# A change to a kernel

A Trainium2 kernel in Tile for eight cores. Each change is traced through the code before it is run; then its result is given, and at the end why.

## The inputs

From the reference program:

~~~python
D_MODEL = 1024
BATCH = 1
SEQ = 2048
DEPTH = 1
HEAD_DIM = 64
N_ATTN_HEADS = 8
N_HGRN_HEADS = 8
ATTN_WIDTH = N_ATTN_HEADS * HEAD_DIM
HGRN_WIDTH = N_HGRN_HEADS * HEAD_DIM
MIX_WIDTH = ATTN_WIDTH + HGRN_WIDTH
IN_PROJ_WIDTH = 3 * ATTN_WIDTH + 4 * HGRN_WIDTH
DILATED_CONFIGS = ((128, 1), (512, 4), (2048, 16))
ATTN_BLOCK = 128
HGRN_CHUNK = 32
N_GROUPS = 4
EXPERTS_PER_GROUP = 8
N_EXPERTS = N_GROUPS * EXPERTS_PER_GROUP
EXPERT_TOP_K = 2
D_EXPERT = 512
MOE_BLOCK = 128
EPS = 1e-6
kernel_name = "hybrid_dilated_attn_hgrn2_hmoe"
_drawn_inputs = setup_float32
def setup_float32(seed: int = 0) -> dict:
    key = jax.random.key(0)
    ks = jax.random.split(key, 16)
    f32 = jnp.float32
    nrm = lambda k, shape, scale: jax.random.normal(k, shape, f32) * scale
    L = DEPTH
    return {
        "x": jax.random.normal(ks[0], (BATCH, SEQ, D_MODEL), f32),
        "norm1_g": 1.0 + nrm(ks[1], (L, D_MODEL), 0.05),
        "w_in": nrm(ks[2], (L, D_MODEL, IN_PROJ_WIDTH), D_MODEL ** -0.5),
        "attn_norm_g": 1.0 + nrm(ks[3], (L, ATTN_WIDTH), 0.05),
        "hgrn_gamma": nrm(ks[4], (L + 1, HGRN_WIDTH), 0.1),
        "hgrn_norm_g": 1.0 + nrm(ks[5], (L, HGRN_WIDTH), 0.05),
        "w_out": nrm(ks[6], (L, MIX_WIDTH, D_MODEL), MIX_WIDTH ** -0.5),
        "norm2_g": 1.0 + nrm(ks[7], (L, D_MODEL), 0.05),
        "w_group": nrm(ks[8], (L, D_MODEL, N_GROUPS), D_MODEL ** -0.5),
        "b_group": nrm(ks[9], (L, N_GROUPS), 0.01),
        "w_router": nrm(ks[10], (L, D_MODEL, N_EXPERTS), D_MODEL ** -0.5),
        "b_router": nrm(ks[11], (L, N_EXPERTS), 0.01),
        "w_gate": nrm(ks[12], (L, N_EXPERTS, D_MODEL, D_EXPERT), D_MODEL ** -0.5),
        "w_up": nrm(ks[13], (L, N_EXPERTS, D_MODEL, D_EXPERT), D_MODEL ** -0.5),
        "w_down": nrm(ks[14], (L, N_EXPERTS, D_EXPERT, D_MODEL), D_EXPERT ** -0.5),
        "norm_f_g": 1.0 + nrm(ks[15], (D_MODEL,), 0.05),
    }
def setup_float32(seed=0):
    import zlib
    import numpy as np
    out = dict(_drawn_inputs(seed))
    spreads = {}
    factors = {'hgrn_gamma': 3.522, 'b_group': 5.21, 'b_router': 4.602}
    for name, (base, spread) in spreads.items():
        noise = np.random.default_rng([zlib.crc32(name.encode()), seed]).standard_normal(out[name].shape)
        drawn = base * np.exp(spread * noise) if base else spread * noise
        out[name] = __import__('jax').numpy.asarray(drawn.astype(out[name].dtype))
    for name, factor in factors.items():
        out[name] = (out[name] * factor).astype(out[name].dtype)
    return out
def setup_inputs():
    return {k: jnp.asarray(v).astype(jnp.bfloat16) for k, v in setup_float32(0).items()}
~~~

## The kernel

This version passes the check below. Parts that the changes do not touch are left out, as marked.

~~~python
import numpy as np
from concourse import mybir
import concourse.bass as bass
from concourse.replica_groups import get_cc_xor_peer_info
AF = mybir.ActivationFunctionType
ALU = mybir.AluOpType
AX = mybir.AxisListType
f32 = mybir.dt.float32
bf = mybir.dt.bfloat16
f16 = mybir.dt.float16
u16 = mybir.dt.uint16
u32 = mybir.dt.uint32
i32 = mybir.dt.int32
EPS = 1e-6
NEG = -1e30
DILS = (1, 4, 16)
DYN = True
def input_shard_spec():
    ax = ("core_a", "core_b", "hbm")
    return {
        "w_gate": (None, ax, None, None),
        "w_up": (None, ax, None, None),
        "w_down": (None, ax, None, None),
    }
# ... lines 25 to 32 left out
    at = ((p[:, None] // 32 == p[None, :] // 32) & (p[:, None] <= p[None, :])).astype(np.float32)
# ... lines 34 to 41 left out
def kernel(tc, ins, outs):
# ... lines 43 to 49 left out
    with contextlib.ExitStack() as es:
        cp = es.enter_context(tc.sbuf_pool(name="const", bufs=1))
        W = dict(es=es)
        S = front(tc, ins, cp, c_big, c_tab, pid, W)
        back(tc, ins, out, cp, S, W)
GRP = [list(range(8))]
def front(tc, ins, cp, c_big, c_tab, pid, W):
    nc = tc.nc
    import contextlib
    ET_ = mybir.EngineType
# ... lines 60 to 63 left out
    cst = cp.tile([128, 896], f32, name="cst")
    tab = cp.tile([128, 8], f32, name="tab")
    ident = cp.tile([128, 128], bf, name="ident")
    ident16 = cp.tile([128, 128], f16, name="ident16")
    tri = cp.tile([128, 128], bf, name="tri")
    g1 = cp.tile([128, 8], bf, name="g1")
    gam = cp.tile([128, 2], bf, name="gam")
    SB = [cp.tile([128, 16, 64], f16, name=f"SB{a}") for a in range(2)]
    RX = [cp.tile([128, 2, 8, 64], f16, name=f"RX{a}") for a in range(2)]
    nhalf = cp.tile([128, 16], f32, name="nhalf")
    epsb = W["epsb"] = cp.tile([128, 1], f32, name="epsb")
    nc.gpsimd.memset(epsb[:], EPS)
    xo = W["xo"] = cp.tile([128, 2, 1024], bf, name="xo")
    wo = W["wo"] = cp.tile([128, 8, 1024], f16, name="wo")
    wg = W["wg"] = cp.tile([128, 4, 8, 512], bf, name="wg")
    wu = W["wu"] = cp.tile([128, 4, 8, 512], bf, name="wu")
    gc = W["gc"] = cp.tile([128, 8], bf, name="gc")
    wr = W["wr"] = cp.tile([128, 8, 36], bf, name="wr")
    br = W["br"] = cp.tile([128, 36], bf, name="br")
    K = W["K"] = {}
    for n_, sh, dt_ in (("io16", [128, 16], f32), ("tok1", [128, 16], f32), ("dmy", [128, 2], f32), ("iog", [128, 32], f32),
                        ("sel", [16, 8, 128], f16), ("ones", [128, 128], bf), ("rm", [128, 4, 16], f32), ("wrh", [128, 8, 36], f16),
                        ("L", [128, 2, 40], f32), ("io16h", [128, 16], f16), ("tok1h", [128, 16], f16)):
        K[n_] = cp.tile(sh, dt_, name=n_)
    D = W["D"] = tc.dram_tile([2304, 1024], bf, name="Dacc")
    fp = es.enter_context(tc.sbuf_pool(name="front", bufs=1))
    psum = es.enter_context(tc.psum_pool(name="psf", bufs=1))
    PT = lambda shape, dt: psum.tile(shape, dt, name="pt", bufs=2)
    PP = lambda shape, dt: psum.tile(shape, dt, name="pp", bufs=2)
    X = lambda n, shape, dt: psum.tile(shape, dt, name=f"X{n % 4}")
    es.enter_context(tc.manual_schedule(engines={mybir.EngineType.SP}))
# ... lines 95 to 103 left out
    qT = fp.tile([65, 2048], bf, name="qT")
    kT = fp.tile([65, 2048], bf, name="kT")
    Fx = fp.tile([128, 1024], f32, name="Fx")
    Qx = fp.tile([128, 1024], bf, name="Qx")
    V = fp.tile([128, 3, 16, 65], bf, name="V")
    VI = fp.tile([128, 16, 64], bf, name="VI")
    G = fp.tile([128, 16, 64], bf, name="G")
    B = fp.tile([128, 3, 2, 256], bf, name="B")
    ATm = fp.tile([128, 128], bf, name="ATm")
    lbd = fp.tile([128, 1], f32, name="lbd")
    lb = fp.tile([128, 1], f32, name="lb")
    oml = fp.tile([128, 1], f32, name="oml")
    noml = fp.tile([128, 1], f32, name="noml")
    decR = fp.tile([128, 32, 32], f32, name="decR")
    rmask = decR[:].rearrange("p a b -> p (a b)").bitcast(bf)[:, 0:1024]
    one = fp.tile([128, 1], f32, name="one")
    nc.gpsimd.memset(one[:], 1.0)
    Mx = fp.tile([128, 32], f32, name="Mx")
    Mx2 = fp.tile([128, 16], f32, name="Mx2")
    z = fp.tile([128, 256], bf, name="z")
    nc.gpsimd.memset(z[:], 0.0)
    sQ = fp.tile([128, 1024], bf, name="sQ")
    qs = fp.tile([128, 1024], bf, name="qs")
    sGt = fp.tile([128, 16, 64], bf, name="sGt")
    gate = fp.tile([128, 16, 64], bf, name="gate")
    g1f = fp.tile([128, 8], f32, name="g1f")
# ... lines 130 to 132 left out
    def qsel(t, c, b):
        if c == 0:
            return t[:, 128 * b:128 * b + 128]
        if c == 1:
            r, n = b // 4, b % 4
            return t[:, 512 * n:512 * n + 512].rearrange("p (j r) -> p r j", r=4)[:, r]
        return t[:].rearrange("p (j r) -> p r j", r=16)[:, b]
    def ksel(t, c, b, nb):
        if c == 0:
            return t[:, 128 * b:128 * (b + nb)]
        if c == 1:
            r, n = b // 4, b % 4
            return t[:, 512 * n:512 * (n + nb)].rearrange("p (j r) -> p r j", r=4)[:, r]
        return t[:].rearrange("p (j r) -> p r j", r=16)[:, b]
    def pass1(c, blks, mk):
        per = 4 if c == 2 else 2
        for n0 in range(0, len(blks), per):
# ... lines 150 to 158 left out
            for b, a, bb, n in todo:
                dump = fp.tile([128, 256], bf, name="dump", bufs=2)
# ... lines 161 to 163 left out
    def PTP():
        alt[0] ^= 1
        return PT if alt[0] else PP
    def dzero(q):
        nc.sync.dma_start(out=D[256 * q:256 * q + 256].rearrange("(p a) (b f) -> p (a b) f", p=128, f=256),
                          in_=z[:].unsqueeze(1).to_broadcast([128, 8, 256]))
    hp = tc.sbuf_pool(name="hT", bufs=1, side="right")
    with hp as pa:
        w_sb = pa.tile([128, 8, 448], f16, name="w_sb")
        w_bf = pa.tile([128, 8, 448], bf, name="w_bf")
# ... lines 174 to 176 left out
        hTo = [pa.tile([128, 8, 128], f16, name=f"hTo{i}") for i in range(2)]
        hT = [pa.tile([128, 8, 8, 128], f16, name=f"hT{i}") for i in range(2)]
        ssq = pa.tile([128, 2], f32, name="ssq")
        rs = pa.tile([128, 2], f32, name="rs")
        nc.vector.tensor_copy(ident16[:], identf)
        for i in range(2):
            sq = pa.tile([128, 1024], bf, name="sq")
            xn = pa.tile([128, 1024], f16, name="xn", bufs=2)
# ... lines 185 to 214 left out
        def wload(g, src):
            for w_, n_ in ((wg, "w_gate"), (wu, "w_up")):
                nc.gpsimd.tensor_copy(w_[0:1, g, 0, 0:1], src)
                nc.scalar.dma_start(out=w_[:, g], in_=ins[n_][0, g].rearrange("(k p) f -> p k f", p=128))
        wload(0, hT[1][0:1, 0, 0, 0:1])
        es.enter_context(tc.manual_schedule(engines={ET_.PE, ET_.DVE, ET_.Activation, ET_.Pool}))
        xi = 0
        pend1 = []
        def step():
            if pend1:
                pass1(*pend1.pop(0), lambda: PT)
# ... lines 226 to 273 left out
    wd = W["wd"] = wdp.tile([128, 4, 4, 1024], bf, name="wd")
# ... lines 275 to 277 left out
    tl = f2.tile([128, 1024], f32, name="tl")
    b = f2.tile([128, 1024], f32, name="b")
    eb = f2.tile([128, 1024], f32, name="eb")
    mts = f2.tile([32, 128], bf, name="mts")
    m0 = f2.tile([128, 16], bf, name="m0")
    m1 = f2.tile([128, 4, 4], bf, name="m1")
    mm = f2.tile([128, 16], bf, name="mm")
    gcf = cp.tile([128, 8], f32, name="gcf")
# ... lines 286 to 288 left out
    dec = f2.tile([128, 32], f32, name="dec")
    Dc = f2.tile([128, 33], f32, name="Dc")
    zz = f2.tile([128, 32], f32, name="zz")
    AT = f2.tile([128, 16, 128], bf, name="AT")
    KE = qs[:].rearrange("p (a b) -> p a b", a=16)
    dSs = f2.tile([128, 64, 32], f32, name="dSs")
    Sy = f2.tile([128, 64, 32], bf, name="Sy")
    E0 = f2.tile([128, 64], bf, name="E0")
    ss = f2.tile([128, 16], f32, name="ss")
    rl = f2.tile([128, 16], f32, name="rl")
# ... lines 299 to 390 left out
    for c in (1, 0):
        cur, w = [], 0
        for b_ in range(16):
            last = (b_ == 15) if c == 0 else (b_ % 4 == 3)
            n = 128 if last else 256
            if w + 256 > 512:
                work.append((c, cur, w)); cur, w = [], 0
            cur.append((b_, w, n)); w += 256
        work.append((c, cur, 512))
    first = [True] * 4
    OT = []
    def scores(c, blks, w):
        ps = PT([128, 512], f32)
        if c == 2:
            bm = B[:, c, 1, 0:128].unsqueeze(1).to_broadcast([128, 4, 128])
            pv = ps[:].rearrange("p (a b) -> p a b", a=4)
        else:
            bm = B[:, c, 1, :].unsqueeze(1).to_broadcast([128, 2, 256])
            pv = ps[:].rearrange("p (a b) -> p a b", a=2)
        nc.tensor.matmul(pv, ident[:], bm, start=True, stop=False, skip_group_check=True)
        for (b_, o_, n) in blks:
            nc.tensor.matmul(ps[:, o_:o_ + n], ksel(kT, c, b_, 1), ksel(qT, c, b_, n // 128), start=False, stop=True, skip_group_check=True)
        P = f2.tile([128, 512], bf, name="P", bufs=3)
        wv = blks[-1][1] + blks[-1][2]
        nc.scalar.activation(P[:, 0:wv], ps[:, 0:wv], AF.Exp)
        return P
    def pv_(c, blks, w, P):
        for (b_, o_, n) in blks:
            if c == 2:
                nc.tensor.matmul(O2[b_ // 4][:, b_ % 4, :], V[:, 2, b_, :], P[:, o_:o_ + 128], start=True, stop=True, skip_group_check=True)
            elif c == 1:
                r, nn = b_ // 4, b_ % 4
                for q in range(n // 128):
                    nc.tensor.matmul(OT[nn + q][:].rearrange("p (j r) -> p r j", r=4)[:, r], V[:, 1, b_, :], P[:, o_ + 128 * q:o_ + 128 * q + 128],
                                     start=first[nn + q], stop=False, skip_group_check=True)
                    first[nn + q] = False
            else:
                t0 = 128 * b_
                if t0 // 512 == (t0 + n - 1) // 512:
                    nc.tensor.matmul(OT[t0 // 512][:, t0 % 512:t0 % 512 + n], V[:, 0, b_, :], P[:, o_:o_ + n], start=False, stop=b_ == 15, skip_group_check=True)
                else:
                    for q in range(2):
                        t1 = t0 + 128 * q
                        nc.tensor.matmul(OT[t1 // 512][:, t1 % 512:t1 % 512 + 128], V[:, 0, b_, :], P[:, o_ + 128 * q:o_ + 128 * q + 128], start=False, stop=True, skip_group_check=True)
    dSf = dSs[:].rearrange("p a b -> p (a b)")
    osb, osq = dSf[:, 0:1024], dSf[:, 1024:2048]
    def hgrn_out():
        O = [PP([128, 8, 64], f32) for h in range(2)]
        for i in range(16):
            hf = i // 8
            hs = slice(64 * hf, 64 * hf + 64)
            m = i % 8
            nc.tensor.matmul(O[hf][:, m, :], AT[:, i, :], VI[:, i, :], start=m == 0, stop=False, skip_group_check=True)
            if hf:
                nc.tensor.matmul(O[hf][:, m, :], q_in2[hs, 128 * m:128 * m + 128], E0[hs, :], start=False, stop=False, skip_group_check=True)
            for k in range(4):
                cc = 128 * m + 32 * k
                if m == 0 and k == 0:
                    continue
                nc.tensor.matmul(O[hf][32 * k:32 * k + 32, m, :], q_in[hs, cc:cc + 32], Sy[hs, :, 4 * m + k - 1],
                                 start=False, stop=m == 7, skip_group_check=True, tile_position=(64 * hf, 32 * k))
        return O
    def wdload(e):
        nc.gpsimd.tensor_copy(wd[0:1, e, 0, 0:1], nhalf[0:1, 0:1])
        nc.sync.dma_start(out=wd[:, e], in_=ins["w_down"][0, e].rearrange("(k p) f -> p k f", p=128))
    def hgrn_norm(O):
        for hf in range(2):
            cs = slice(512 * hf, 512 * hf + 512)
            nc.scalar.activation(osq[:, cs], O[hf][:].rearrange("p a b -> p (a b)"), AF.Square)
            nc.vector.tensor_reduce(ss[:, 8 * hf:8 * hf + 8], osq[:, cs].rearrange("p (a b) -> p a b", b=64), axis=AX.X, op=ALU.add)
            nc.vector.tensor_tensor(osb[:, cs].rearrange("p (a b) -> p a b", b=64), O[hf][:], gate[:, 8 * hf:8 * hf + 8, :], op=ALU.mult)
    def hgrn_send():
        nc.scalar.activation(ss[:], ss[:], AF.Ln, scale=1.0 / 64, bias=epsb[:])
        nc.scalar.activation(ss[:], ss[:], AF.Exp, scale=-0.5)
        for hf in range(2):
            cs = slice(512 * hf, 512 * hf + 512)
            nc.vector.tensor_tensor(SB[1][:, 8 * hf:8 * hf + 8], osb[:, cs].rearrange("p (a b) -> p a b", b=64),
                                    ss[:, 8 * hf:8 * hf + 8].unsqueeze(2).to_broadcast([128, 8, 64]), op=ALU.mult)
        cc.remote_dma_broadcast_einops(RX[1][:], SB[1][:], remote_sem=cc.sems[0], rearrange="R p (i S) f -> S p i R f")
        wdload(3)
        cc.wait_inc(cc.sems[0], 16, acquire=[RX[1][:]])
    def send(i):
        cc.remote_dma_broadcast_einops(RX[0][:, i], SB[0][:, 8 * i:8 * i + 8], remote_sem=cc.sems[1 + i], rearrange="R p S f -> S p R f")
        if i == 0:
            wdload(1)
        cc.wait_inc(cc.sems[1 + i], 16, acquire=[RX[0][:, i]])
    def fin_a(g):
        OTs = tl[0:65, 512 * (g % 2):512 * (g % 2) + 512]
        nc.vector.tensor_tensor(OTs, OT[g][:], O2h[g // 2][0:65, 512 * (g % 2):512 * (g % 2) + 512], op=ALU.add)
    def fin_b(g):
        OTs = tl[0:65, 512 * (g % 2):512 * (g % 2) + 512]
        pt = PP([128, 4, 65], f32)
        for j in range(4):
            nc.tensor.transpose(pt[:, j, :], OTs[:, 128 * j:128 * j + 128], cst[0:65, 512:577])
        nc.vector.reciprocal(rl[:, 4 * g:4 * g + 4], pt[:, :, 64])
        nc.vector.tensor_tensor(SB[0][:, 4 * g:4 * g + 4, :], pt[:, :, 0:64], rl[:, 4 * g:4 * g + 4].unsqueeze(2).to_broadcast([128, 4, 64]), op=ALU.mult)
    xh = W["xh"] = wd[:, 0].rearrange("p a f -> p (a f)").bitcast(f32).rearrange("p (i f) -> p i f", i=2)
    mxh = SB[1][:].rearrange("p a b -> p (a b)").rearrange("p (i k t) -> p i k t", i=2, k=4)
    def hmix(i):
        pt = PP([128, 4, 128], f16)
        for k in range(4):
            nc.tensor.transpose(pt[:, k, :], RX[1][:, i, 2 * k:2 * k + 2, :].rearrange("p a b -> p (a b)"), ident16[:])
        nc.vector.tensor_copy(mxh[:, i], pt[:])
    def hproj(i, hf, mk=PP):
        cs = slice(512 * hf, 512 * hf + 512)
        po = mk([128, 512], f32)
        for k in range(4):
            nc.tensor.matmul(po[:], mxh[:, i, k, :], wo[:, 4 + k, cs], start=k == 0, stop=k == 3)
        nc.vector.tensor_tensor(xh[:, i, cs], po[:], xo[:, i, cs], op=ALU.add)
    LOOK, HG = 2, 5
    HQ = {}
    ccx = tc.collective(replica_groups=GRP, shared_outs=[RX[1][:], RX[0][:]], sems=3)
    cc = ccx.__enter__()
    Ps = {}
    for n in range(len(work) + LOOK):
        if n < len(work):
            Ps[n] = scores(*work[n])
# ... lines 508 to 517 left out
        if m < 4:
            for h in range(2):
                nc.scalar.copy(O2h[h][0:65].rearrange("p (j r) -> p r j", r=16)[:, 4 * m:4 * m + 4], O2[m][:, :, 64 * h:64 * h + 64])
            if m == 3:
                OT.extend(X(b_, [65, 512], f32) for b_ in range(4))
        m0_ = m - 12
        if m0_ >= 1 and m0_ % 2 == 1:
            fin_a(m0_ // 2)
        if m0_ >= 2 and m0_ % 2 == 0:
            fin_b(m0_ // 2 - 1)
            if m0_ == 4:
                send(0)
        for f_ in HQ.get(n, ()):
            f_()
    fin_b(3)
    send(1)
    hmix(0)
    hproj(0, 0)
    hproj(0, 1)
    hmix(1)
    W["hproj"] = hproj
    ccx.__exit__(None, None, None)
    es.close()
    return dict(SB=SB, RX=RX, cst=cst, tab=tab, ident=ident, ident16=ident16, identf=identf, tri=tri, nhalf=nhalf)
def back(tc, ins, out, cp, S, W):
    nc = tc.nc
    import contextlib
    es = contextlib.ExitStack()
    bp = es.enter_context(tc.sbuf_pool(name="back", bufs=1))
    ident, ident16, tri, tab, nhalf, SB = S["ident"], S["ident16"], S["tri"], S["tab"], S["nhalf"], S["SB"]
    wd = W["wd"]
    g2 = bp.tile([128, 1024], bf, name="g2")
    gf = bp.tile([128, 1024], bf, name="gf")
    x2 = bp.tile([128, 2, 1024], f32, name="x2")
    RY1 = bp.tile([128, 8, 1024], bf, name="RY1")
    st = bp.tile([128, 16], f32, name="st")
    K = W["K"]
    io16, tok1, dmy, iog, sel, ones, rm, io16h, tok1h = (K[n_] for n_ in ("io16", "tok1", "dmy", "iog", "sel", "ones", "rm", "io16h", "tok1h"))
    hd = tc.dram_tile([2048, 1024], f16, name="hd")
    info = bp.tile([128, 2, 4], f32, name="info")
    IN = bp.tile([128, 8, 8], f32, name="IN")
    with tc.sbuf_pool(name="pc", bufs=1) as pc, tc.psum_pool(name="pxt", bufs=2) as pxt, tc.psum_pool(name="pxq", bufs=2) as pxq, tc.psum_pool(name="px", bufs=4) as px:
        RX = S["RX"]
        sq = pc.tile([128, 2, 1024], f16, name="sq")
        h2 = pc.tile([128, 2, 1024], f16, name="h2")
        mxT = pc.tile([128, 2, 8, 128], f16, name="mxT")
        h2T = pc.tile([128, 2, 8, 128], f16, name="h2T")
        wrh, L = K["wrh"], K["L"]
        gm = pc.tile([128, 2, 8], f32, name="gm")
        gi = pc.tile([128, 2, 8], u32, name="gi")
        gs = pc.tile([128, 2], f32, name="gs")
        em = pc.tile([128, 2, 8], f32, name="em")
        ei = pc.tile([128, 2, 8], u32, name="ei")
        EL = pc.tile([128, 2, 32], f32, name="EL")
        ngm = pc.tile([128, 2], f32, name="ngm")
        Z = pc.tile([128, 2, 8], f32, name="Z")
        ex = pc.tile([128, 2, 4], f32, name="ex")
# ... lines 575 to 577 left out
        ET = mybir.EngineType
        with tc.manual_schedule(engines={ET.PE, ET.DVE, ET.Activation}):
            def mixT(a, i):
                pt = pxt.tile([128, 4, 128], f16, name="pt")
                for k in range(4):
                    nc.tensor.transpose(pt[:, k, :], RX[a][:, i, 2 * k:2 * k + 2, :].rearrange("p a b -> p (a b)"), ident16[:])
                o = 4 * a
                if i:
                    nc.vector.tensor_copy(mxT[:, i, o:o + 4], pt[:])
                else:
                    nc.scalar.copy(mxT[:, i, o:o + 2], pt[:, 0:2])
                    nc.vector.tensor_copy(mxT[:, i, o + 2:o + 4], pt[:, 2:4])
            def rms_attn(i):
                nc.scalar.activation(sq[:, i, 0:512].rearrange("p (a b) -> p a b", b=64), RX[0][:, i], AF.Square, accum_out=st[:, i:i + 1])
                nc.scalar.activation(st[:, i:i + 1], st[:, i:i + 1], AF.Ln, scale=1.0 / 512, bias=W["epsb"][:])
                nc.scalar.activation(st[:, i:i + 1], st[:, i:i + 1], AF.Exp, scale=-0.5)
            def attn(i):
                rms_attn(i)
                for hf in range(2):
                    cs = slice(512 * hf, 512 * hf + 512)
                    pa = (px if i else pxq).tile([128, 512], f32, name="po")
                    for k in range(4):
                        nc.tensor.matmul(pa[:], mxT[:, i, k, :], W["wo"][:, k, cs], start=k == 0, stop=k == 3)
                    nc.vector.scalar_tensor_tensor(x2[:, i, cs], pa[:], st[:, i:i + 1], W["xh"][:, i, cs], op0=ALU.mult, op1=ALU.add)
                    if hf:
                        nc.vector.tensor_scalar(st[:, 8 + 2 * i:9 + 2 * i], st[:, 8 + 2 * i:9 + 2 * i], 1.0 / 1024, EPS, op0=ALU.mult, op1=ALU.add)
                    nc.scalar.activation(sq[:, i, cs], x2[:, i, cs], AF.Square, accum_out=st[:, 8 + 2 * i + hf:9 + 2 * i + hf])
            def norm2(i):
                nc.scalar.activation(st[:, 2 + i:3 + i], st[:, 9 + 2 * i:10 + 2 * i], AF.Ln, scale=1.0 / 1024, bias=st[:, 8 + 2 * i:9 + 2 * i])
                nc.scalar.activation(st[:, 2 + i:3 + i], st[:, 2 + i:3 + i], AF.Exp, scale=-0.5)
                for hf in range(2):
                    cs = slice(512 * hf, 512 * hf + 512)
                    nc.vector.scalar_tensor_tensor(h2[:, i, cs], x2[:, i, cs], st[:, 2 + i:3 + i], g2[:, cs], op0=ALU.mult, op1=ALU.mult)
            def route_a(i):
                pt2 = pxt.tile([128, 8, 128], f16, name="pt")
                for k in range(8):
                    nc.tensor.transpose(pt2[:, k, :], h2[:, i, 128 * k:128 * k + 128], ident16[:])
                nc.scalar.copy(h2T[:, i, 0:4], pt2[:, 0:4])
                nc.vector.tensor_copy(h2T[:, i, 4:8], pt2[:, 4:8])
                pl = pxt.tile([128, 36], f32, name="pt")
                for k in range(8):
                    nc.tensor.matmul(pl[:], h2T[:, i, k, :], wrh[:, k, :], start=k == 0, stop=k == 7)
                return pl
            def route_b(i, pl):
                return [
                    lambda: nc.vector.tensor_tensor(L[:, i, 0:4], pl[:, 0:4], W["br"][:, 0:4], op=ALU.add),
                    lambda: nc.vector.tensor_tensor(L[:, i, 8:40], pl[:, 4:36], W["br"][:, 4:36], op=ALU.add),
                    lambda: nc.vector.max(gm[:, i], L[:, i, 0:8]),
                    lambda: nc.vector.max_index(gi[:, i], gm[:, i], L[:, i, 0:8]),
                    lambda: nc.vector.tensor_copy(gs[:, i:i + 1], gi[:, i, 0:1]),
                    lambda: nc.vector.tensor_scalar(ngm[:, i:i + 1], gm[:, i, 0:1], -1.0, None, op0=ALU.mult),
                    lambda: nc.scalar.activation(ex[:, i], L[:, i, 0:4], AF.Exp, bias=ngm[:, i:i + 1], accum_out=Z[:, i, 0:1]),
                    lambda: nc.vector.tensor_scalar(EL[:, i], iog[:], gs[:, i:i + 1], -1.0, op0=ALU.is_equal, op1=ALU.add),
                    lambda: nc.vector.scalar_tensor_tensor(EL[:, i], EL[:, i], 1e30, L[:, i, 8:40], op0=ALU.mult, op1=ALU.add),
                    lambda: nc.vector.max(em[:, i], EL[:, i]),
                    lambda: nc.vector.max_index(ei[:, i], em[:, i], EL[:, i]),
                    lambda: nc.vector.tensor_copy(info[:, i, 0:2], ei[:, i, 0:2]),
                    lambda: nc.vector.tensor_tensor(Z[:, i, 1:2], em[:, i, 1:2], em[:, i, 0:1], op=ALU.subtract),
                    lambda: nc.scalar.activation(Z[:, i, 2:3], Z[:, i, 1:2], AF.Exp),
                    lambda: nc.vector.scalar_tensor_tensor(Z[:, i, 3:4], Z[:, i, 2:3], 1.0, Z[:, i, 0:1], op0=ALU.add, op1=ALU.mult),
                    lambda: nc.vector.reciprocal(info[:, i, 2:3], Z[:, i, 3:4]),
                    lambda: nc.vector.tensor_tensor(info[:, i, 3:4], info[:, i, 2:3], Z[:, i, 2:3], op=ALU.mult),
                ]
            mixT(0, 0)
            attn(0)
            for hf in range(2):
                W["hproj"](1, hf, lambda sh, dt_: px.tile(sh, dt_, name="po"))
            mixT(0, 1)
            norm2(0)
            attn(1)
            pl0 = route_a(0)
            norm2(1)
            pl1 = route_a(1)
            for o0, o1 in zip(route_b(0, pl0), route_b(1, pl1)):
                o0()
                o1()
        nc.scalar.activation(st[0:1, 10:11], info[0:1, 1, 3:4], AF.Silu)
        hv = hd[:].rearrange("(i r p) f -> p i r f", r=8, i=2)
        with tc.collective(replica_groups=GRP, shared_outs=[hd[:], IN[:]], sems=3) as cc:
            cc.remote_dma_broadcast_einops(hv[:, 0], h2[:, 0], remote_sem=cc.sems[0], repeat="R p f -> S p R f")
            cc.remote_dma_broadcast_einops(IN[:], info[:].rearrange("p a b -> p (a b)"), remote_sem=cc.sems[2], repeat="R p f -> S p R f")
            cc.remote_dma_broadcast_einops(hv[:, 1], h2[:, 1], remote_sem=cc.sems[1], repeat="R p f -> S p R f")
            cc.wait_inc(cc.sems[0], 16, acquire=[hd[0:1024]])
            cc.wait_inc(cc.sems[2], 16, acquire=[IN[:]])
            cc.wait_inc(cc.sems[1], 16, acquire=[hd[1024:2048]])
    INv = IN[:].rearrange("p r (i c) -> p i r c", c=4)
    er = bp.tile([128, 2, 16], f32, name="er")
    eq = bp.tile([128, 2, 4, 16], f32, name="eq")
    mkb = bp.tile([128, 64], bf, name="mkb")
    gat = bp.tile([128, 4, 16], f16, name="gat")
    inc = bp.tile([128, 4, 16], f32, name="inc")
    pos = bp.tile([128, 64], f32, name="pos")
    cm = bp.tile([128, 4], f32, name="cm")
    cn = bp.tile([1, 8], i32, name="cn")
    ci = bp.tile([128, 2], i32, name="ci")
    for k in range(2):
        nc.vector.tensor_scalar(er[:, k].rearrange("p (i r) -> p i r", i=2), INv[:, :, :, k], tab[:, 3:4], None, op0=ALU.subtract)
        nc.vector.tensor_tensor(eq[:, k], er[:, k].unsqueeze(1).to_broadcast([128, 4, 16]), io16[:, 0:4].unsqueeze(2).to_broadcast([128, 4, 16]), op=ALU.is_equal)
    nc.vector.tensor_tensor(mkb[:].rearrange("p (a b) -> p a b", a=4), eq[:, 0], eq[:, 1], op=ALU.add)
    ms = contextlib.ExitStack()
    def moe_pools(tag):
        P = dict(mq=ms.enter_context(tc.sbuf_pool(name="mq" + tag, bufs=2)),
                 m1=ms.enter_context(tc.psum_pool(name="m1" + tag, bufs=2)), m2=ms.enter_context(tc.psum_pool(name="m2" + tag, bufs=1)))
        P["gu"] = [P["m2"].tile([128, 2, 256], f32, name=f"gu{j}") for j in range(2)]
        P["py"] = [[P["m2"].tile([128, 512], f32, name=f"py{j}{h}") for h in range(2)] for j in range(2)]
        for t_ in [g_[:].rearrange("p a b -> p (a b)") for g_ in P["gu"]] + [P["py"][1][hf][:] for hf in range(2)]:
            nc.scalar.activation(t_.rearrange("p (a b) -> p a b", b=64), mkb[:].unsqueeze(1).to_broadcast([128, 8, 64]), AF.Copy, scale=0.0)
        return P
    PA = moe_pools("a")
    if True:
        pf = PA["m1"].tile([128, 2, 64], f32, name="mt")
        nc.tensor.matmul(pf[:, 1], ones[:], mkb[:], start=True, stop=True)
        nc.tensor.matmul(pf[:, 0], tri[:], mkb[:], start=True, stop=True)
        for k in range(2):
            for i in range(2):
                nc.vector.tensor_tensor(eq[:, k, :, 8 * i:8 * i + 8], eq[:, k, :, 8 * i:8 * i + 8], INv[:, i, :, 2 + k].unsqueeze(1).to_broadcast([128, 4, 8]), op=ALU.mult)
        nc.vector.tensor_tensor(gat[:], eq[:, 0], eq[:, 1], op=ALU.add)
        nc.vector.tensor_tensor_scan(inc[:].rearrange("p a b -> p (a b)"), rm[:].rearrange("p a b -> p (a b)"), pf[:, 1], 0.0, op0=ALU.mult, op1=ALU.add)
        nc.vector.tensor_tensor(pos[:], inc[:].rearrange("p a b -> p (a b)"), pf[:, 1], op=ALU.subtract)
        nc.vector.scalar_tensor_tensor(pos[:], pos[:], 1e6, pf[:, 0], op0=ALU.add, op1=ALU.add)
    nc.vector.tensor_tensor(pos[:], pos[:], mkb[:], op=ALU.mult)
    nc.vector.tensor_scalar(cn[:, 0:4], inc[0:1, :, 15], 1.0, 256.0, op0=ALU.max, op1=ALU.min)
    nc.vector.tensor_scalar(cn[:, 4:8], inc[0:1, :, 15], 128.5, 511.0, op0=ALU.is_gt, op1=ALU.mult)
    nc.vector.tensor_scalar(cn[:, 4:8], cn[:, 4:8], 1, None, op0=ALU.add)
    nc.vector.tensor_reduce(cm[:, 0:1], inc[:, :, 15], axis=AX.X, op=ALU.max)
    nc.vector.tensor_scalar(ci[:, 0:1], cm[:, 0:1], 255.0, None, op0=ALU.add)
    nc.vector.tensor_scalar(ci[:, 1:2], ci[:, 0:1], 8, None, op0=ALU.arith_shift_right)
    T_ = dict(pi=bp.tile([128, 3, 64], i32, name="pi"), pfh=bp.tile([128, 2, 64], f16, name="pfh"), OL=bp.tile([128, 64, 16], f16, name="OL"),
              OH=bp.tile([128, 64, 16], f16, name="OH"), TG=bp.tile([128, 64, 2, 16], f16, name="TG"), Ls=bp.tile([16, 4, 2, 2, 8], f16, name="Ls"),
              sl=bp.tile([128, 4, 2, 2], f32, name="sl"), ig=bp.tile([128, 4, 2], u32, name="ig"), isc=bp.tile([128, 4, 2], u32, name="isc"),
              zt=bp.tile([128, 4, 2], f32, name="zt"), cg=bp.tile([1, 4, 2], i32, name="cg"))
    def moe_round(PM, dyn):
        if True:
            mq, m1 = PM["mq"], PM["m1"]
            pi, pfh, OL, OH, TG, Ls, sl = T_["pi"], T_["pfh"], T_["OL"], T_["OH"], T_["TG"], T_["Ls"], T_["sl"]
            nc.vector.tensor_scalar(pi[:, 0], pos[:], -1e6, None, op0=ALU.add)
            nc.vector.tensor_scalar(pi[:, 1], pi[:, 0], 15, None, op0=ALU.bitwise_and)
            nc.vector.tensor_scalar(pi[:, 2], pi[:, 0], 4, None, op0=ALU.arith_shift_right)
            nc.vector.tensor_copy(pfh[:], pi[:, 1:3])
            iob = io16h[:].unsqueeze(1).to_broadcast([128, 16, 16])
            pL = m1.tile([16, 4, 32], f32, name="mt")
            pS = m1.tile([128, 4, 4], f32, name="mt")
            for e in range(4):
                es_ = slice(16 * e, 16 * e + 16)
                nc.vector.tensor_tensor(OH[:, es_, :], pfh[:, 1, es_].unsqueeze(2).to_broadcast([128, 16, 16]), iob, op=ALU.is_equal)
                nc.vector.tensor_tensor(OL[:, es_, :], pfh[:, 0, es_].unsqueeze(2).to_broadcast([128, 16, 16]), iob, op=ALU.is_equal)
                nc.vector.tensor_tensor(TG[:, es_, 0, :], OH[:, es_, :], tok1h[:].unsqueeze(2).to_broadcast([128, 16, 16]), op=ALU.mult)
                nc.vector.tensor_tensor(TG[:, es_, 1, :], OH[:, es_, :], gat[:, e].unsqueeze(2).to_broadcast([128, 16, 16]), op=ALU.mult)
                for T in range(16):
                    nc.tensor.matmul(pL[:, e, :], OL[:, 16 * e + T, :], TG[:, 16 * e + T].rearrange("p a b -> p (a b)"), start=T == 0, stop=T == 15)
                nc.vector.tensor_copy(Ls[:, e].rearrange("p k t h -> p (k t h)"), pL[:, e])
                for h in range(8):
                    nc.tensor.matmul(pS[:, e], sel[:, h, :], Ls[:, e].rearrange("p k t h -> p h (k t)")[:, h], start=h == 0, stop=h == 7)
                nc.vector.tensor_copy(sl[:, e].rearrange("p k t -> p (k t)"), pS[:, e])
                nc.vector.tensor_scalar(T_["ig"][:, e], sl[:, e, 0, :], -1.0, 0.0, op0=ALU.add, op1=ALU.max)
            if dyn:
                nc.vector.scalar_tensor_tensor(T_["cg"][:], T_["ig"][0:1, 3:4, :].to_broadcast([1, 4, 2]), 0, cn[:].rearrange("p (k e) -> p e k", e=4), op0=ALU.mult, op1=ALU.add)
            ig, isc, zt = T_["ig"], T_["isc"], T_["zt"]
            nc.vector.scalar_tensor_tensor(zt[:], sl[:, :, 0, :], 0.0, dmy[:].unsqueeze(1).to_broadcast([128, 4, 2]), op0=ALU.is_equal, op1=ALU.mult)
            nc.vector.scalar_tensor_tensor(isc[:], zt[:], -1.0, sl[:, :, 0, :], op0=ALU.add, op1=ALU.add)
            srn, srd = [], []
            def shapes(e):
                if not dyn:
                    return
                v = [nc.values_load(T_["cg"][0:1, e, k:k + 1], engines=[mybir.EngineType.PE], min_val=1, max_val=256 * k + 256, skip_runtime_bounds_check_because="clamped on DVE when written") for k in range(2)]
                srn.append(nc.tensor.shape_register(2 * e))
                srd.append(nc.tensor.shape_register(2 * e + 1))
                tc.keep_in_program_order(nc.tensor.move_shape([srn[e], srd[e]], [[(1, v[0])], [(1, v[1])]]))
            def mmul(o, l, r, reg, **k):
                if dyn:
                    o, r = o.shape_from_register(reg), r.shape_from_register(reg)
                return nc.tensor.matmul(o, l, r, **k)
            XT = {}
            def prep(e, t):
                if t == 0:
                    XT[e] = mq.tile([128, 8, 256], bf, name="XT")
                xg = mq.tile([128, 1024], f16, name="xg", bufs=3)
                nc.gpsimd.indirect_dma_start(out=xg[:], out_offset=None, in_=hd[:], in_offset=bass.IndirectOffsetOnAxis(ap=ig[:, e, t:t + 1], axis=0))
                if dyn and e == 0 and t:
                    nc.gpsimd.tensor_copy(wd[0:1, 0, 0, 0:1], xg[0:1, 0:1])
                    nc.sync.dma_start(out=wd[:, 0], in_=ins["w_down"][0, 0].rearrange("(k p) f -> p k f", p=128))
                for h in range(2):
                    pt = PM["py"][t][h][:].bitcast(f16)[:, 0:512].rearrange("p (a b) -> p a b", b=128)
                    for k in range(4):
                        nc.tensor.transpose(pt[:, k, :], xg[:, 512 * h + 128 * k:512 * h + 128 * k + 128], ident16[:])
                    o = XT[e][:, 4 * h:4 * h + 4, 128 * t:128 * t + 128]
                    if h:
                        nc.vector.tensor_copy(o, pt)
                    else:
                        nc.scalar.copy(o, pt)
            for t in range(2):
                prep(0, t)
            for e in range(4):
                shapes(e)
                hid = mq.tile([128, 4, 256], bf, name="hid")
                for f in range(4):
                    gu = PM["gu"][f % 2]
                    fs = slice(128 * f, 128 * f + 128)
                    for k in range(8):
                        mmul(gu[:, 0], W["wg"][:, e, k, fs], XT[e][:, k, :], srn[e] if dyn else None, start=k == 0, stop=k == 7)
                    for k in range(8):
                        mmul(gu[:, 1], W["wu"][:, e, k, fs], XT[e][:, k, :], srn[e] if dyn else None, start=k == 0, stop=k == 7)
                    sl_ = mq.tile([128, 256], f32, name="sl_")
                    nc.scalar.activation(sl_[:], gu[:, 0], AF.Silu)
                    nc.vector.tensor_tensor(hid[:, f, :], gu[:, 1], sl_[:], op=ALU.mult)
                    if f >= 2 and e < 3:
                        prep(e + 1, f - 2)
                YY = mq.tile([128, 2, 1024], bf, name="Y")
                for t in range(2):
                    py = PM["py"][t]
                    Y = YY[:, t]
                    for hf in range(2):
                        for f in range(4):
                            l, r = hid[:, f, 128 * t:128 * t + 128], wd[:, e, f, 512 * hf:512 * hf + 512]
                            if t and dyn:
                                mmul(py[hf][:], l, r, srd[e], start=f == 0, stop=f == 3)
                            else:
                                nc.tensor.matmul(py[hf][:], l, r, start=f == 0, stop=f == 3)
                    nc.scalar.activation(Y[:, 0:512], py[0][:], AF.Copy, scale=sl[:, e, 1, t:t + 1])
                    nc.vector.tensor_scalar(Y[:, 512:1024], py[1][:], sl[:, e, 1, t:t + 1], None, op0=ALU.mult)
                    sc = nc.gpsimd.indirect_dma_start(out=W["D"][:], out_offset=bass.IndirectOffsetOnAxis(ap=isc[:, e, t:t + 1], axis=0), in_=Y, in_offset=None, compute_op=ALU.add)
                    if t:
                        tc.declare_no_dep(sc.ins, prev.ins, reason="the two slot tiles of an expert hold different tokens and different spare rows")
                    prev = sc
    moe_round(PA, DYN)
    ms.close()
    R = nc.values_load(ci[0:1, 1:2], min_val=0, max_val=8)
    with tc.For_i(1, R):
        nc.vector.tensor_scalar(pos[:], pos[:], -256.0, None, op0=ALU.add)
        PB = moe_pools("b")
        moe_round(PB, False)
        ms.close()
    ET = mybir.EngineType
    with tc.sbuf_pool(name="pe", bufs=1) as pe, tc.psum_pool(name="pz", bufs=2) as pz:
        RY = [W["wo"].bitcast(bf), RY1]
        fo = pe.tile([128, 2, 1024], bf, name="fo")
        sq = pe.tile([128, 1024], bf, name="sq3")
        xhl = pe.tile([128, 2, 2, 1024], bf, name="xhl")
        FO = [W["wu"][:, 2 * i:2 * i + 2].rearrange("p a k f -> p (a k f)").rearrange("p (r f) -> p r f", r=8) for i in range(2)]
        PCS = [(i, slice(512 * h, 512 * h + 512)) for i in range(2) for h in range(2)]
        tm = pe.tile([128, 2, 512], f32, name="tm")
# ... lines 819 to 823 left out
        with tc.manual_schedule(engines={ET.PE, ET.DVE, ET.Activation}):
            warm = pz.tile([128, 512], f32, name="warm", bufs=1)
            pzs = [[pz.tile([128, 512], f32, name=f"pz{i}{hf}", bufs=1) for hf in range(2)] for i in range(2)]
            for i in range(2):
                nc.scalar.copy(xhl[:, 0, i], x2[:, i])
                nc.vector.tensor_tensor(xhl[:, 1, i], x2[:, i], xhl[:, 0, i], op=ALU.subtract)
            nc.scalar.preload_act_table_set("natural_log_exp_and_others")
# ... lines 831 to 834 left out
            for j in range(8):
                nc.tensor.matmul(warm[:], ident[:], xhl[:, 1, 1, 0:512], start=True, stop=True)
            for i in range(2):
                for hf in range(2):
# ... lines 839 to 842 left out
                    if hf == 0:
                        nc.vector.tensor_scalar(st[:, 12 + 2 * i:13 + 2 * i], st[:, 12 + 2 * i:13 + 2 * i], 1.0 / 1024, EPS, op0=ALU.mult, op1=ALU.add)
                        nc.vector.tensor_tensor(tm[:, i], pzs[i][0][:], gf[:, 0:512], op=ALU.mult)
                nc.scalar.activation(st[:, 4 + i:5 + i], st[:, 13 + 2 * i:14 + 2 * i], AF.Ln, scale=1.0 / 1024, bias=st[:, 12 + 2 * i:13 + 2 * i])
# ... lines 847 to 849 left out
        LANE = [[None, 0, 0, 0, 1, 1, 1, 1], [None, 2, 2, 2, 2, 3, 3, 3]]
        with tc.collective(replica_groups=GRP, shared_outs=[FO[0], FO[1]], sems=4, stream="p2p") as cc:
            for arm in tc.SwitchCoreId([ET.Pool, ET.SP], n=128):
                r = arm.logical % 8
                h = get_cc_xor_peer_info(arm.logical, r, node_id_4=arm.node_id_4)
                if r:
                    for i in range(2):
                        cc.remote_dma(FO[i][:, r], fo[:, i, :], remote_sem=cc.sems[LANE[i][r]], pid=h.peer_pid, routing_id=h.peer_routing_id, dma_engine_mask=h.peer_dma_mask)
                else:
                    bits = [0] + [get_cc_xor_peer_info(arm.logical + q, q, node_id_4=arm.node_id_4).peer_dma_mask.bit_count() for q in range(1, 8)]
                    cc.wait_entry_barrier(synchronizes=[])
# ... lines 861 to 869 left out
~~~

## The check

Each version is built for the chip and then run in the instruction-level simulator with its race detector on. The run must end, and the outputs must be finite and agree with the reference within bounds. A version can fail by a data race, a semaphore race, a deadlock, NaN or inf, wrong values, a read of memory that it has not written, or a refusal by the build. The simulator fills memory that was never written with NaN and refuses most reads of bytes that still belong to an earlier tile. Tile gives a tile its slot at its first write; tiles of one tag take their slots in the order in which the code first writes them, while other ready work may be reordered; a deadlock over slots is found when the kernel is built.

## Change 1, to the kernel above

~~~diff
--- before.py
+++ after.py
@@ -668,7 +668,7 @@
     inc = bp.tile([128, 4, 16], f32, name="inc")
     pos = bp.tile([128, 64], f32, name="pos")
     cm = bp.tile([128, 4], f32, name="cm")
-    cn = bp.tile([1, 8], i32, name="cn")
+    cn = bp.tile([1, 12], i32, name="cn")
     ci = bp.tile([128, 2], i32, name="ci")
     for k in range(2):
         nc.vector.tensor_scalar(er[:, k].rearrange("p (i r) -> p i r", i=2), INv[:, :, :, k], tab[:, 3:4], None, op0=ALU.subtract)
@@ -699,13 +699,15 @@
     nc.vector.tensor_scalar(cn[:, 0:4], inc[0:1, :, 15], 1.0, 256.0, op0=ALU.max, op1=ALU.min)
     nc.vector.tensor_scalar(cn[:, 4:8], inc[0:1, :, 15], 128.5, 511.0, op0=ALU.is_gt, op1=ALU.mult)
     nc.vector.tensor_scalar(cn[:, 4:8], cn[:, 4:8], 1, None, op0=ALU.add)
+    nc.vector.tensor_scalar(cn[:, 8:12], cn[:, 0:4], -128.0, 1.0, op0=ALU.add, op1=ALU.max)
     nc.vector.tensor_reduce(cm[:, 0:1], inc[:, :, 15], axis=AX.X, op=ALU.max)
     nc.vector.tensor_scalar(ci[:, 0:1], cm[:, 0:1], 255.0, None, op0=ALU.add)
     nc.vector.tensor_scalar(ci[:, 1:2], ci[:, 0:1], 8, None, op0=ALU.arith_shift_right)
     T_ = dict(pi=bp.tile([128, 3, 64], i32, name="pi"), pfh=bp.tile([128, 2, 64], f16, name="pfh"), OL=bp.tile([128, 64, 16], f16, name="OL"),
               OH=bp.tile([128, 64, 16], f16, name="OH"), TG=bp.tile([128, 64, 2, 16], f16, name="TG"), Ls=bp.tile([16, 4, 2, 2, 8], f16, name="Ls"),
               sl=bp.tile([128, 4, 2, 2], f32, name="sl"), ig=bp.tile([128, 4, 2], u32, name="ig"), isc=bp.tile([128, 4, 2], u32, name="isc"),
-              zt=bp.tile([128, 4, 2], f32, name="zt"), cg=bp.tile([1, 4, 2], i32, name="cg"))
+              zt=bp.tile([128, 4, 2], f32, name="zt"), cg=bp.tile([1, 4, 3], i32, name="cg"))
+    NSR = 12
     def moe_round(PM, dyn):
         if True:
             mq, m1 = PM["mq"], PM["m1"]
@@ -731,18 +733,20 @@
                 nc.vector.tensor_copy(sl[:, e].rearrange("p k t -> p (k t)"), pS[:, e])
                 nc.vector.tensor_scalar(T_["ig"][:, e], sl[:, e, 0, :], -1.0, 0.0, op0=ALU.add, op1=ALU.max)
             if dyn:
-                nc.vector.scalar_tensor_tensor(T_["cg"][:], T_["ig"][0:1, 3:4, :].to_broadcast([1, 4, 2]), 0, cn[:].rearrange("p (k e) -> p e k", e=4), op0=ALU.mult, op1=ALU.add)
+                nc.vector.scalar_tensor_tensor(T_["cg"][:], T_["ig"][0:1, 3:4, 0:1].to_broadcast([1, 4, 3]), 0, cn[:].rearrange("p (k e) -> p e k", e=4), op0=ALU.mult, op1=ALU.add)
             ig, isc, zt = T_["ig"], T_["isc"], T_["zt"]
             nc.vector.scalar_tensor_tensor(zt[:], sl[:, :, 0, :], 0.0, dmy[:].unsqueeze(1).to_broadcast([128, 4, 2]), op0=ALU.is_equal, op1=ALU.mult)
             nc.vector.scalar_tensor_tensor(isc[:], zt[:], -1.0, sl[:, :, 0, :], op0=ALU.add, op1=ALU.add)
-            srn, srd = [], []
+            srn, srd, srt = [], [], []
             def shapes(e):
                 if not dyn:
                     return
-                v = [nc.values_load(T_["cg"][0:1, e, k:k + 1], engines=[mybir.EngineType.PE], min_val=1, max_val=256 * k + 256, skip_runtime_bounds_check_because="clamped on DVE when written") for k in range(2)]
-                srn.append(nc.tensor.shape_register(2 * e))
-                srd.append(nc.tensor.shape_register(2 * e + 1))
-                tc.keep_in_program_order(nc.tensor.move_shape([srn[e], srd[e]], [[(1, v[0])], [(1, v[1])]]))
+                v = [nc.values_load(T_["cg"][0:1, e, k:k + 1], engines=[mybir.EngineType.PE], min_val=1, max_val=(256, 512, 128)[k], skip_runtime_bounds_check_because="clamped on DVE when written") for k in range(3)]
+                srs = [nc.tensor.shape_register((3 * e + k) % NSR) for k in range(3)]
+                srn.append(srs[0])
+                srd.append(srs[1])
+                srt.append(srs[2])
+                tc.keep_in_program_order(nc.tensor.move_shape(srs, [[(1, v_)] for v_ in v]))
             def mmul(o, l, r, reg, **k):
                 if dyn:
                     o, r = o.shape_from_register(reg), r.shape_from_register(reg)
@@ -756,10 +760,16 @@
                 if dyn and e == 0 and t:
                     nc.gpsimd.tensor_copy(wd[0:1, 0, 0, 0:1], xg[0:1, 0:1])
                     nc.sync.dma_start(out=wd[:, 0], in_=ins["w_down"][0, 0].rearrange("(k p) f -> p k f", p=128))
+                short = dyn and e > 0 and t == 1
                 for h in range(2):
-                    pt = PM["py"][t][h][:].bitcast(f16)[:, 0:512].rearrange("p (a b) -> p a b", b=128)
+                    pt = PM["py"][t][h][:] if short else PM["py"][t][h][:].bitcast(f16)[:, 0:512]
+                    pt = pt.rearrange("p (a b) -> p a b", b=128)
                     for k in range(4):
-                        nc.tensor.transpose(pt[:, k, :], xg[:, 512 * h + 128 * k:512 * h + 128 * k + 128], ident16[:])
+                        xk = xg[:, 512 * h + 128 * k:512 * h + 128 * k + 128]
+                        if short:
+                            mmul(pt[:, k, :], xk, ident16[:], srt[e], start=True, stop=True)
+                        else:
+                            nc.tensor.transpose(pt[:, k, :], xk, ident16[:])
                     o = XT[e][:, 4 * h:4 * h + 4, 128 * t:128 * t + 128]
                     if h:
                         nc.vector.tensor_copy(o, pt)
@@ -768,7 +778,8 @@
             for t in range(2):
                 prep(0, t)
             for e in range(4):
-                shapes(e)
+                if e == 0:
+                    shapes(0)
                 hid = mq.tile([128, 4, 256], bf, name="hid")
                 for f in range(4):
                     gu = PM["gu"][f % 2]
@@ -780,6 +791,8 @@
                     sl_ = mq.tile([128, 256], f32, name="sl_")
                     nc.scalar.activation(sl_[:], gu[:, 0], AF.Silu)
                     nc.vector.tensor_tensor(hid[:, f, :], gu[:, 1], sl_[:], op=ALU.mult)
+                    if f == 2 and e < 3:
+                        shapes(e + 1)
                     if f >= 2 and e < 3:
                         prep(e + 1, f - 2)
                 YY = mq.tile([128, 2, 1024], bf, name="Y")
~~~

### Trace

1. Hunks in order.
 - `cn` grows from 8 to 12 int32 on one partition.
 - A new DVE op fills `cn[:, 8:12]`. `cg` becomes [1,4,3], and `NSR = 12`.
 - The `cg` op broadcasts `ig[0:1, 3:4, 0:1]` to [1,4,3].
 - `shapes` loads three values, takes three shape registers per expert, and fills a third list `srt`.
 - In `prep`, for dyn, e > 0 and t = 1, the four transposes into `py[1][h]` become matmuls against `ident16`. They write fp32 at a register-held width.
 - `shapes(0)` is called at e = 0; later calls move to f == 2 of the preceding expert.

2. Counts. `cn[:, 0:4]` holds clamp(count, 1, 256), and `cn[:, 4:8]` holds 1 or 512. The new line computes max(cn[0:4] − 128, 1) in DVE fp32, exact for these integers. Counts 0, 100, 128, 129, 200 and 256 give 1, 1, 1, 1, 72 and 128. Its input is written two lines earlier on the same engine. The Trainium skill's Vector page warns that the drain does not make a same-engine read-after-write safe. The operands are tile accesses, though, and Tile orders this RAW and its wait. The output is 4-byte in SBUF.

3. Layout of `cg`. `cn[:].rearrange("p (k e) -> p e k", e=4)` on 12 elements gives k = 3, so element (e,k) is cn[4k+e]. For e = 2 these are cn[2], cn[6] and cn[10]: count, down width and tail width. The first operand is [1,1,1] broadcast to [1,4,3], multiplied by 0. Its `ig` entry for expert 3 is written by the last trip of the e loop. All three shapes agree. The limits `(256, 512, 128)[k]` match the clamps.

4. Registers. `(3 * e + k) % NSR` gives 0–2, 3–5, 6–8 and 9–11, so the modulo never wraps. Can `shapes(e+1)`, issued while expert e still has matmuls to run, overwrite a width in use? No: f = 3 of expert 0 and its down projection use registers 0 and 1, while the early move writes 3, 4 and 5. The previous highest index was 7 and is now 11. The Trainium skill does not say how many shape registers PE has, nor how many one `move_shape` may name. This stays an unknown of the builder, with no evidence of refusal.

5. Are the lists filled before use? `shapes(0)` precedes the first gate matmul. At e = 0, f = 2, `shapes(1)` runs, then `prep(1, 0)`, which is not short. At f = 3, `prep(1, 1)` uses `srt[1]`. At e = 2, `shapes(3)` gives `srt[3]`. At e = 3 the guard `e < 3` stops both. `prep(0, 1)` has short false, so it needs no `srt`. With dyn False, `shapes` returns and short is False; `srn[e] if dyn else None` stays safe. The loop's second round is unchanged.

6. The replacement operation. A matmul gives lhsT.T @ rhs. With `xk` as stationary [128 tokens, 128 features] and the first n columns of `ident16` as moving, out[feature, j] = xk[j, feature] for j < n. This is the wanted transpose. Both operands are fp16 in SBUF. The output is fp32 PSUM, which the tensor engine writes for non-transposes. Multiplying by 1 and adding zeros is exact, provided every gathered row is finite. Empty slots have `ig` = max(0 − 1, 0) = 0, so they gather row 0 of `hd`, a real row.

7. Bank geometry. Without the bitcast, `py[1][h]` is [128,512] fp32, viewed as [128,4,128]: 4 × 512 B = 2048 B, one bank exactly. Each k writes at byte 512k, at most 512 B. Each call has start=True, which clears bits over the bank but not data, as the PSUM page states. Nothing accumulates across k, so clearing earlier bits costs nothing. Each group also stops before the next starts. `shape_from_register` acts on a unit-step free dimension of 128, with the register holding (1, n), n ≤ 128.

8. The readers. `nc.vector.tensor_copy(o, pt)` and `nc.scalar.copy(o, pt)` read all 128 columns, though only n were written. Are columns n..127 written memory? `moe_pools` zeroes `PM["py"][1][hf]` for both hf over all 512 columns, before any matmul. `prep(0, 1)` then writes fp16 transposes over the first 1024 bytes. So at `prep(1, 1)` stale columns are fp16 pairs seen as fp32 in the first half and zeros in the second. No byte is unwritten, and the owner is the same tile.

9. Can such a pair be NaN or inf as fp32? An fp32 exponent of all ones needs the upper fp16's five exponent bits all ones, meaning inf or NaN in `xg`. Finite `h2` excludes that. An fp16 in 4..8 has exponent 17 and gives an fp32 exponent of at most 143, about 2^16, which is finite in bf16. For `prep(2, 1)` and `prep(3, 1)`, the bank holds earlier down results, identity products or the same leftovers, all finite.

10. Does junk reach arithmetic? It lands in XT columns 128+n..255. Gate and up matmuls read min(max(count,1),256) columns. Count 200 gives n = 72 and reads 0..199; 128+72 = 200, exact. Count 256 gives n = 128, all valid. Count 128 or less reads none of the tail, and count 129 reads column 128, written with n = 1. So no junk column is consumed.

11. Down projection for t = 1. With count ≤ 128, `srd` is 1, so `py[1]` columns 1..511 are stale when read into Y. The leftovers are now fp32 features and step 9's junk, multiplied by `sl[:, e, 1, 1]`. That scale is zero for empty slots, because no one-hot term contributes. Finite times zero is zero, and `isc` sends those rows to spare rows through `dmy`. With count > 128 all 512 columns are rewritten with start=True.

12. Ordering on `py[1][h]`. The PE matmuls, the copy out on ACT (h = 0) or DVE (h = 1), and expert e's down matmuls all touch one tile. Tile's bank tracking serialises engine pairs there, so full-width copies cannot collide with PE writes. The next down matmul waits on the copy as a WAR. The code uses the same tile handles before and after, so no alias is hidden.

13. Could the moved `shapes` deadlock? It waits on `cg`, which depends on `ig` and `cn`, all made before `prep(0, 0)`. None depends on XT, gu or py. The move is traced after f = 2's gate and up matmuls and before `prep(e+1, 0)`'s transposes, which need nothing later. XT has two slots: XT[2] is first written during expert 1, after expert 0's readers, in unchanged order.

14. Weighing. The riskiest access is the full-width read of a partly written bank. It is closed by the zero fill of `py[1]` in `moe_pools` and by `srn` stopping at the same token count as `srt`. What remains is the unstated limit on shape registers or on loads per move. The forecast is that the check passes.

Verdict before the run: it passes the check (chance of passing: 84 in 100).

### Result

The version was refused by the build.

~~~text
AssertionError: this matmul with shape_from_register operands is refused. Verified on hardware, with 128 partitions in rhs and in out at tile_position (0, 0): bf16 without a perf_mode; fp8 DoubleRow / DoubleRowSwInterleave without is_transpose. Got perf_mode=None, rhs dtype float16, 128 partitions in rhs and 128 in out at (0, 0), is_transpose=false on TRN2
~~~

## Trying a fix

The message refuses a matmul whose operands take their shape from a register: its rhs is float16, with 128 partitions in rhs and out, no perf_mode and is_transpose false. Without a perf_mode only bf16 is accepted. The call is `mmul(pt[:, k, :], xk, ident16[:], srt[e], start=True, stop=True)`, first reached in `prep(1, 1)`. Change 1 routes float16 `ident16` through `shape_from_register` there. The gate, up and down calls pass bf16 `XT` and `wd`, so no other printed call has the slip. A repair that keeps the register-held shape has to supply a bf16 rhs; `ident` is one. Casting `xg` in place to bf16 also avoids mixing fp16 with bf16 and needs no new tile. The values are unaffected, because the copy into bf16 `XT` rounded them to bf16 anyway.

~~~diff
--- before.py
+++ after.py
@@ -762,11 +762,15 @@
                     nc.sync.dma_start(out=wd[:, 0], in_=ins["w_down"][0, 0].rearrange("(k p) f -> p k f", p=128))
                 short = dyn and e > 0 and t == 1
+                xs = xg[:]
+                if short:
+                    xs = xg[:].bitcast(bf)
+                    nc.vector.tensor_copy(xs, xg[:])
                 for h in range(2):
                     pt = PM["py"][t][h][:] if short else PM["py"][t][h][:].bitcast(f16)[:, 0:512]
                     pt = pt.rearrange("p (a b) -> p a b", b=128)
                     for k in range(4):
-                        xk = xg[:, 512 * h + 128 * k:512 * h + 128 * k + 128]
+                        xk = xs[:, 512 * h + 128 * k:512 * h + 128 * k + 128]
                         if short:
-                            mmul(pt[:, k, :], xk, ident16[:], srt[e], start=True, stop=True)
+                            mmul(pt[:, k, :], xk, ident[:], srt[e], start=True, stop=True)
                         else:
                             nc.tensor.transpose(pt[:, k, :], xk, ident16[:])
~~~

The short matmuls now have bf16 on both sides, no perf_mode and 128 partitions at (0, 0), the form the message lists. The in-place cast keeps each 2-byte element at its own address, and Tile orders it after the gather and before the matmuls. No SBUF is added. The refusal stopped the build at expert 1, so shape registers 6 to 11 are untested; a limit below 12 would show next. That is the main risk, ahead of the bitcast write, and passing remains the likelier outcome. Chance of passing: 73 in 100.

The patched version passed the check.

The run confirms that the bf16 form is accepted and that shape registers up to 11 build; nothing ran on a chip. The patch cures the fault for the check and keeps the change. It adds a DVE cast that the short matmuls wait for; `ident` without that cast was not tested alone. The forecast's "stopped the build at expert 1" is a likely reading: the message names no line, and `prep(1, 1)` is called in expert 0's trip. Its "shape registers 6 to 11 are untested" is too wide: the kernel before the change took registers 0 to 7 and passed, so only 8 to 11 were new.

## Why change 1 failed

The builder accepts a matmul whose operands are shaped from a register only in listed forms, and without a `perf_mode` the listed form is bf16. The rule comes from the message. Before the change, `prep` used `nc.tensor.transpose` with fixed shapes, and `mmul` moved only `XT[e]` and `wd` slices, both declared `bf`. That kept the f16 identity out of every register-shaped call.

On a chip. The build refuses this version, so no program exists and nothing reaches a chip.

The trace in hindsight. Step 6 went wrong. It wrote "Both operands are fp16 in SBUF" and tested the matmul only for its arithmetic and its fp32 output. It assumed that a form legal for an ordinary matmul is legal with a register-held shape. Steps 4 and 14 put the remaining risk on the number of shape registers and loads per move. The patched version keeps twelve registers and three loads per move, and it passed.

The printed code showed a difference to test: every earlier `mmul` moves a `bf` operand, while the new call moves an `f16` tile. That contrast alone did not give the rule, but it marked the new operand form as unproven. The forecast of a pass treated it as closed.

Step 2 also miscounts. The line that writes `cn[:, 0:4]` stands three lines before the new op, with the two `cn[:, 4:8]` lines between. The dependency finding is unaffected.

To carry over. When a change gives a matmul operands made by `shape_from_register`, compare the moving operand's dtype, `perf_mode`, transpose flag, partition counts and tile position with the forms the builder accepts; without a `perf_mode`, the message lists bf16 only.
